# A change to a kernel

A Trainium2 kernel in Tile. Each change is traced through the code before it is run; then its result is given, and at the end why.

## The inputs

From the reference program:

~~~python
D_MODEL = 1024
BATCH = 1
SEQ = 512
DEPTH = 2
HEAD_DIM = 64
D_MIX = D_MODEL
HA = (D_MIX // 2) // (2 * HEAD_DIM)
HB = (D_MIX // 4) // HEAD_DIM
HC = (D_MIX // 4) // HEAD_DIM
WA = HA * 2 * HEAD_DIM
WB = HB * HEAD_DIM
WC = HC * HEAD_DIM
ROT_DIM = HEAD_DIM // 4
ROPE_THETA = 500000.0
Q_BLOCK = 128
LN_EPS = 1e-5
SUBLN_EPS = 1e-5
DEEPNORM_ALPHA = (2 * DEPTH) ** 0.25
DEEPNORM_BETA = (8 * DEPTH) ** -0.25
SPLIT_SIZES = (WA, WA, WA, WA, WB, WB, WB, HB, WB, WC, WC, WC, WC)
VALUE_SEGMENTS = (2, 6, 11)
D_IN = sum(SPLIT_SIZES)
SPLIT_POINTS = tuple(int(v) for v in np.cumsum(SPLIT_SIZES)[:-1])
DEPTH_2 = 1
A_HEADS = 4
A_HEAD_DIM = 128
IDX_HEADS = 8
IDX_DIM = 64
TOPK_MAX = 256
B_HEADS = 4
B_KEY_DIM = 128
B_VAL_DIM = 128
B_CHUNK = 64
C_HEADS = 4
C_Q_RANK = 384
C_KV_RANK = 256
C_NOPE = 128
C_ROPE = 64
C_V = 128
ROPE_THETA_2 = 10000.0
REL_BUCKETS = 32
REL_MAX_DIST = 128
D_FF = -(-8 * D_MODEL // (3 * 256)) * 256
QBLOCK = 128
EPS = 1e-6
N_BRANCH = 3
def setup_inputs(seed=0):
    out = dict(first_inputs(seed))
    for name, value in second_inputs(seed + 1).items():
        if name != "x":
            out[name + "_2"] = value
    return out
def setup_inputs(seed=0):
    import zlib
    import numpy as np
    out = dict(_drawn_inputs(seed))
    spreads = {}
    factors = {'b_forget': 51.825,
     'lambda_q1': 4.075,
     'lambda_q2': 3.062,
     'lambda_k2': 4.246,
     'subln_g': 8.0,
     'mla_q_norm_2': 8.0,
     'mla_kv_norm_2': 8.0,
     'hgrn_out_norm_2': 8.0,
     'attn_norm_2': 4.074,
     'ffn_norm_2': 5.291}
    for name, (base, spread) in spreads.items():
        noise = np.random.default_rng([zlib.crc32(name.encode()), seed]).standard_normal(out[name].shape)
        drawn = base * np.exp(spread * noise) if base else spread * noise
        out[name] = __import__('jax').numpy.asarray(drawn.astype(out[name].dtype))
    for name, factor in factors.items():
        out[name] = (out[name] * factor).astype(out[name].dtype)
    return out
~~~

## The kernel

This version passes the check below. Parts that the changes do not touch are left out, as marked.

~~~python
import math
from itertools import islice
from contextlib import ExitStack, nullcontext
import numpy as np
import concourse.bass as bass
import concourse.tile as tile
from concourse import mybir
from concourse.masks import make_identity
F32 = mybir.dt.float32
F32R = mybir.dt.float32r
BF16 = mybir.dt.bfloat16
I32 = mybir.dt.int32
U32 = mybir.dt.uint32
AF = mybir.ActivationFunctionType
ALU = mybir.AluOpType
AX = mybir.AxisListType
PSUM = bass.MemoryType.PSUM
DRAM = bass.MemoryType.DRAM
P = 128
S = 512
NT = S // P
D = 1024
KD = D // P
NEG = -1e30
HP = 3000
RATES = [2, 2.5, 3, 1.5, 0.7, 8, 2, 1.5, 1.5, 2]
self_end = object()
class Net:
    def __init__(self, ctx, tc, a, out):
        self.ctx, self.tc, self.nc, self.a, self.out = ctx, tc, tc.nc, a, out
        pool = lambda name, bufs=1, **k: ctx.enter_context(tc.tile_pool(name=name, bufs=bufs, **k))
        self.cp = pool("const")
        self.sb = pool("sb")
        self.pool = None
        self.ps = pool("ps", space=PSUM)
        self.dr = pool("dr", space=DRAM)
        self.n = 0
        self.bounds = None
        self.setup()
    def nm(self, s):
        self.n += 1
        return f"{s}_{self.n}"
    def t(self, tag, shape, bufs=None, dt=F32):
        return self.sb.tile(shape, dt, name=self.nm(tag), tag=tag, bufs=bufs)
    def u(self, tag, shape, bufs, dt=F32):
        return self.phase.tile(shape, dt, name=self.nm(tag), tag=tag, bufs=bufs)
    def tp(self, name, side):
        return self.tc.tile_pool(name=name, bufs=1, side=side, reuse_waits="tile")
    def tk(self, shape=None):
        return self.tok.tile(shape or [P, D], F32, name=self.nm("tok"), tag="tok", bufs=self.ntok)
    def slot(self, dt=F32, shape=None):
        return self.u("t2k", shape or [P, S], self.nslot, dt)
    def wa(self, shape=None, dt=F32):
        return self.u("wa", shape or [P, S], self.na, dt)
    def wp(self, shape=None, dt=F32):
        return self.wpool.tile(shape or [P, S], dt, name=self.nm("wp"), tag="wp", bufs=self.npw)
    def p(self, tag, shape=None, dt=F32):
        bufs = self.PS[tag]
        return self.ps.tile(shape or [P, 512], dt, name=self.nm(tag), tag=tag, bufs=bufs)
    PS = {"pj": 3, "s": 3, "tr": 1, "pv": 1}
    @staticmethod
    def merge(main, side, lag, rate):
        due = 0.0
        live = True
        for n, _ in enumerate(main):
            if n >= lag:
                due += rate
            while live and due >= 1.0:
                due -= 1.0
                live = next(side, self_end) is not self_end
        return side
    @staticmethod
    def merging(main, side, rate):
        due = 0.0
        for _ in main:
            due += rate
            while due >= 1.0:
                due -= 1.0
                next(side, None)
            yield
    @staticmethod
    def weave(*gens):
        gens = list(gens)
        while gens:
            for g in list(gens):
                if next(g, self_end) is self_end:
                    gens.remove(g)
                else:
                    yield
    def after(self, inst, other):
        if other is not None:
            self.tc.add_manual_dep(inst.ins, other.ins.name, mybir.DependencyInfo(mybir.DependencyClass.NoSync, mybir.DependencyReason.DATA), reason="issue order")
    def exp_ln(self, before, act):
        x = self.nc.scalar.preload_act_table_set("natural_log_exp_and_others")
        self.after(x, before)
        self.after(act, x)
    def lag(self):
        return self.tc.high_priority(-1000)
    def ahead(self, gen):
        while True:
            with self.tc.high_priority(HP):
                end = next(gen, self_end) is self_end
            if end:
                return
            yield
    @staticmethod
    def run_all(*gens):
        for g in gens:
            for _ in g:
                pass
    def c(self, name, shape, dt=F32):
        return self.cp.tile(shape, dt, name=name, tag=name)
# ... lines 113 to 130 left out
    def weights(self, parts, n, kt=KD, pool=None, later=False):
        nc = self.nc
        def flat(tag, bufs, dt=F32, k=kt):
            m = 1056 if dt == F32 else 2112
            return self.t(tag, [P, m], bufs, dt)[:, :k * n].rearrange("p (k n) -> p k n", k=k)
        if pool:
            hi, lo = (pool.tile([P, kt, n], F32R, name=self.nm(tag), tag=tag, bufs=1) for tag in ("bhi", "blo"))
# ... lines 138 to 157 left out
        def make(act, dve):
            for k, raw in raws:
                self.after(nc.scalar.copy(hi[:, k], raw), act)
                self.after(nc.vector.tensor_sub(lo[:, k], raw, hi[:, k]), dve)
            return hi, lo
        return make if later else (hi, lo)
    def mm3(self, out, wh, wl, xh, xl, nk, start=True, stop=True):
        nc = self.nc
        for k in range(nk):
            nc.tensor.matmul(out, lhsT=wh(k), rhs=xh(k), start=start and k == 0, stop=False)
            nc.tensor.matmul(out, lhsT=wh(k), rhs=xl(k), start=False, stop=False)
            nc.tensor.matmul(out, lhsT=wl(k), rhs=xh(k), start=False, stop=stop and k == nk - 1)
    def proj_t(self, w, c, hT, q=slice(0, S)):
        ps = self.p("pj")[:, q]
        self.mm3(ps, lambda k: w[0][:, k, c:c + P], lambda k: w[1][:, k, c:c + P],
                 lambda k: hT[0][:, k, q], lambda k: hT[1][:, k, q], KD)
        return ps
    def proj_n(self, w, n, hT, t, nk=KD):
        ps = self.p("pj")
        q = slice(t * P, (t + 1) * P)
        self.mm3(ps[:, :n], lambda k: hT[0][:, k, q], lambda k: hT[1][:, k, q],
                 lambda k: w[0][:, k, :], lambda k: w[1][:, k, :], nk)
        return ps[:, :n]
# ... lines 181 to 208 left out
    def root(self, y, s, n, eps, x):
        nc = self.nc
        ln = nc.scalar.activation(y, s, AF.Ln, scale=1.0 / n, bias=self.eps[eps])
        self.after(ln, self.table)
        nc.scalar.activation(y, y, AF.Exp, scale=-0.5)
        nc.vector.tensor_scalar(x, s, -0.5 / n, -0.5 * eps, op0=ALU.mult, op1=ALU.add)
        nc.vector.scalar_tensor_tensor(x, y, x, y, op0=ALU.mult, op1=ALU.mult)
        nc.vector.scalar_tensor_tensor(y, x, 1.5, y, op0=ALU.add, op1=ALU.mult)
    def roots(self, before=None):
        self.table = self.nc.scalar.preload_act_table_set("natural_log_exp_and_others")
        self.after(self.table, before)
    def bcast(self, name, src, n):
        tl = self.tk([P, n])
        self.nc.scalar.dma_start(tl, src.rearrange("(o n) -> o n", o=1).broadcast_to([P, n]))
        return tl
    def split_half(self, hT, t, half, x, tags=("tr", "s")):
        nc = self.nc
        pt = self.p(tags[half], [P, 4, P])
        for j in range(4):
            nc.tensor.transpose(pt[:, j, :], x[:, j * P:(j + 1) * P], self.ident)
        ks = slice(half * 4, half * 4 + 4)
        hi = hT[0][:, ks, t * P:(t + 1) * P]
        lo = hT[1][:, ks, t * P:(t + 1) * P]
        self.last_split = nc.scalar.copy(hi, pt), nc.vector.tensor_sub(lo, pt, hi)
    def split_x(self, hT, t, x, *tags):
        for half in range(2):
            self.split_half(hT, t, half, x[:, half * S:(half + 1) * S], *tags)
    def ln_stats(self):
        return self.t("ln_st", [P, 6], 5)
    def layernorm(self, x, g, b, eps, mv, sums=True):
        nc = self.nc
        if sums:
# ... lines 241 to 251 left out
    def pipe(self, *stages, ahead=False):
        for t in range(NT + len(stages) - 1):
            for s, f in enumerate(stages):
                if 0 <= t - s < NT:
                    with self.tc.high_priority(HP * (1 + NT - t + s)) if ahead else nullcontext():
                        f(t - s)
    def new_hT(self):
        return (self.t("hTh", [P, KD, S], 1, F32R), self.t("hTl", [P, KD, S], 1, F32R))
# ... lines 260 to 272 left out
    def block1(self):
        nc, a = self.nc, self.a
        hres = self.dr.tile([P, NT, D], F32, name="hres")
# ... lines 276 to 288 left out
    def values(self, l, hT, w=None, pool=None):
# ... lines 290 to 294 left out
        if l:
            later = self.weights(self.src1(l, "cv"), 256, later=True)
        wc = None
        def step(t):
            nonlocal wc
            if l and not t:
                wc = later(*self.last_split)
            ps = self.proj_n(w, 260, hT, t)
            nc.scalar.copy(v[t][:, 512:768], ps[:, 0:256])
            nc.vector.tensor_add(lf[:, t, 0:4], ps[:, 256:260], self.bfb[:, l, :])
            if l:
                nc.scalar.copy(v[t][:, 768:1024], self.proj_n(wc, 256, hT, t))
        return step
    def start(self, hT):
# ... lines 309 to 311 left out
        def load(t):
            nc.sync.dma_start(xs[t], a["x"][0, t * P:(t + 1) * P, :])
        gb = self.tok.tile([16, P], F32, name="gb8", tag="gb8")
# ... lines 315 to 320 left out
        for j, r in enumerate((g, b)):
            for k in range(8):
                nc.tensor.matmul(r[k // 4][:, k % 4 * P:k % 4 * P + P], lhsT=self.ident[:16, 8 * j + k:8 * j + k + 1].broadcast_to([16, P]),
                                 rhs=gb, start=True, stop=True)
        def norm(t):
            if t:
# ... lines 327 to 334 left out
            else:
                bs = self.tok.tile([P, 2, 6], F32, name="ln_b", tag="ln_b")
# ... lines 337 to 361 left out
    def small1(self, pool):
        nc, a = self.nc, self.a
        lam = self.c("lam", [P, 2])
        for l in range(2):
            e = self.t("lam_e", [P, 2], 2)
            for j in range(2):
                u = pool.tile([P, 64], F32, name=self.nm("lam_u"), tag="lam", bufs=2)
                v = pool.tile([P, 64], F32, name=self.nm("lam_v"), tag="lam", bufs=2)
# ... lines 370 to 385 left out
    def tokens(self, wide, hT, evac, ws=None):
        ws = ws or [(self.weights(src, n), n) for src, n in wide]
        for t in range(NT):
            for c, (w, n) in enumerate(ws):
                evac(c, t, self.proj_n(w, n, hT, t))
                yield
    def tiles(self, w, hT, evac, n=2):
        for c in range(n):
            evac(c, self.proj_t(w, c * P, hT))
            yield
    def src1(self, l, name, c=0, n=256):
        o = 0
        for nme, k in zip("aq ak av ag bq bk bv bf bg cq ck cv cg".split(),
                          (512, 512, 512, 512, 256, 256, 256, 4, 256, 256, 256, 256, 256)):
            if nme == name:
                return self.a["w_in"][l][:, o + c:o + c + n]
            o += k
    def layer1(self, l, hT, post, nxt):
# ... lines 404 to 408 left out
        def vals(c0, *parts):
            def ev(c, t, ps):
                nc.scalar.copy(v[t][:, c0 + 256 * c:c0 + 256 * c + 256], ps)
            return self.tokens([(src(*p), p[2]) for p in parts], hT, ev)
        early = lambda dt=F32R: self.u("t2k", [P, S], 12, dt)
        late = lambda dt=F32R: self.late.tile([P, S], dt, name=self.nm("lt"), tag="lt", bufs=12)
        lists = {k: [] for k in ("bq", "bk", "cq", "ck", "aq", "ak")}
        gates = {}
        def qk(name, form, slot, c0=0, scale=1.0):
            w = self.weights(src(name, c0), 256)
            def ev(c, ps):
                if name[0] == "a":
                    q, sh = self.wp(), self.wp()
                    nc.vector.stream_shuffle(sh, ps, [(p + 8) % 16 if p < 16 else p for p in range(32)])
                    nc.vector.tensor_mul(q, ps, self.rope_a[:, 0, :])
                    nc.vector.tensor_mul(sh, sh, self.rope_a[:, 1, :])
                    nc.vector.tensor_add(q, q, sh)
                    ps = q
                lists[name].append(form(ps, scale, slot))
            return self.tiles(w, hT, ev)
        def gate(name, c0, k0):
            w = self.weights(src(name, c0), 256)
            def ev(c, ps):
                g = gates[k0 + c] = (self.sub if k0 < 4 else self.gpool).tile([P, S], F32, name=self.nm("g"), tag="g", bufs=4)
                nc.scalar.activation(g, ps, AF.Tanh, scale=0.5)
                nc.vector.scalar_tensor_tensor(g, g, 1.0, ps, op0=ALU.add, op1=ALU.mult)
            return self.tiles(w, hT, ev)
        def main(*parts):
            for f, *args in parts:
                yield from f(*args)
        oo, wait, last = {}, [], []
        def out_bc(k, hh, pv, scale):
            r = slice(hh * 64, hh * 64 + 64)
            g = gates[k][r]
            if scale == 1.0:
                nc.vector.tensor_mul(g, pv[r], g)
            else:
                nc.vector.scalar_tensor_tensor(g, pv[r], scale, g, op0=ALU.mult, op1=ALU.mult)
            if hh:
                finish(k, gates[k])
        def finish(k=None, o=None):
            if k is not None:
                wait.append((k, o))
            while last and wait:
                k, o = wait.pop(0)
                oo[k] = self.split(o, end if k in (2, 3) else early)
        def end(dt):
            return self.tok.tile([P, S], dt, name=self.nm("ox"), tag="ox", bufs=4)
        def out_a(h, pt):
            nc.vector.scalar_tensor_tensor(gates[h], pt, self.gsub[:, l:l + 1], gates[h], op0=ALU.mult, op1=ALU.mult)
            finish(h, gates[h])
        scale = 64 ** -0.5
        rb, rc, ra, rg = RATES[:4]
        with self.tp(f"att{l}", "right") as self.sub:
            with self.tp(f"att{l}g", "right") as self.gpool:
# ... lines 464 to 478 left out
                with self.tp(f"att{l}c", "right") as self.cpool:
# ... lines 480 to 488 left out
                    self.run_all(side)
                last.append(True)
                finish()
            with self.tp(f"bnd{l}", "right") as self.tok:
# ... lines 493 to 499 left out
                def most():
                    W = a["w_out"][l]
# ... lines 502 to 519 left out
                for x, name in ((gl, "ln_g"), (bl, "ln_b")):
                    y = gbp.tile([P, D], F32, name=self.nm(name), tag="gb", bufs=2)
# ... lines 522 to 524 left out
                def rest(t):
                    q = slice(t * P, (t + 1) * P)
                    st = sts[t] = self.ln_stats()
                    for half in range(2):
                        c = slice(half * S, (half + 1) * S)
                        ps = self.p("pj")
                        self.mm3(ps, lambda k: oo[2 + k][0][:, q], lambda k: oo[2 + k][1][:, q],
                                 lambda k: w[0][:, k, c], lambda k: w[1][:, k, c], 2)
                        nc.vector.scalar_tensor_tensor(res[t][:, c], ps, 1.0, res[t][:, c], op0=ALU.mult, op1=ALU.add,
                                                       accum_out=st[:, half:half + 1])
                def norm(t):
                    self.layernorm(res[t], gl, bl, 1e-5, sts[t])
                    nc.sync.dma_start(self.hres[:, t, :], res[t])
# ... lines 538 to 542 left out
                for t in range(1, NT):
                    rest(t)
                self.pipe(*tail, ahead=True)
                left.close()
    def out_tokens(self, W, xh, xl, order, evac):
        for cs in ((0,), (1,), (2, 3)):
            ws = [self.weights(W[:, c * 256:(c + 1) * 256], 256) for c in cs]
            for t in range(NT):
                q = slice(t * P, (t + 1) * P)
                for c, w in zip(cs, ws):
                    ps = self.p("pj")[:, :256]
                    self.mm3(ps, lambda k: xh[k][:, q], lambda k: xl[k][:, q],
                             lambda k: w[0][:, order[k], :], lambda k: w[1][:, order[k], :], 8)
                    evac(c, t, ps)
                    yield
    def stack(self, x, scale, slot):
        nc = self.nc
        res = []
        for r in (0, 64):
            own, rest = slice(r, r + 64), slice(64 - r, 128 - r)
            t = slot()
            nc.scalar.mul(t[own], x[own], scale)
            nc.vector.scalar_tensor_tensor(t[rest], x[own], scale, t[own], op0=ALU.mult, op1=ALU.subtract)
            res.append(t)
        return res
    def twice(self, x, scale, slot):
        nc = self.nc
        res = [slot() for _ in range(4)]
        for t, u, r in zip(res, res[2:], (0, 64)):
            own, rest = slice(r, r + 64), slice(64 - r, 128 - r)
            nc.scalar.mul(t[own], x[own], scale)
            nc.vector.scalar_tensor_tensor(u[own], x[own], scale, t[own], op0=ALU.mult, op1=ALU.subtract)
            nc.vector.tensor_copy(t[rest], t[own])
            nc.gpsimd.tensor_copy(u[rest], u[own])
        return res
    def dots(self, sc, stacked, twice, hh, rows, cols, stop=False):
        nc = self.nc
        nc.tensor.matmul(sc, lhsT=stacked[:, rows], rhs=twice[hh][:, cols], start=True, stop=False)
        return nc.tensor.matmul(sc, lhsT=stacked[:, rows], rhs=twice[2 + hh][:, cols], start=False, stop=stop)
    def masked(self, p, sc, w, least, mask=None):
        self.nc.vector.tensor_tensor_reduce(p[:, :w], sc[:, :w], self.maskw[:, S - w:] if mask is None else mask, scale=1.0,
                                            scalar=3e38, op0=ALU.add, op1=ALU.min, accum_out=least)
    def transpose_to(self, dst, src, n, after=None):
        nc = self.nc
        pt = self.p("tr", [P, 4, P])
        with self.lag():
            for j in range(n):
                x = nc.tensor.transpose(pt[:, j, :], src[:, j * P:(j + 1) * P], self.ident)
                if j == 0:
                    self.after(x, after)
        nc.scalar.copy(dst[:, :n, :], pt[:, :n, :])
        return x
    def att_b(self, bq, bk, v, lf, out, slot):
# ... lines 596 to 614 left out
        C, cu = self.sub.tile([P, S], F32R, name=self.nm("g"), tag="g", bufs=4), cum[0:16]
# ... lines 616 to 624 left out
        for pr in range(2):
            vv = lambda k, c=512 + pr * P: v[k][:, c:c + P]
            for hh in range(2):
                h = pr * 2 + hh
                pv = self.p("pv")
                for i in range(NT):
# ... lines 631 to 634 left out
                    self.dots(sc[:, :n], bq[pr][hh], bk[pr], hh, qi, slice(0, n))
                    scored = nc.tensor.matmul(sc[:, :n], lhsT=self.pick[:, h, :], rhs=C[:, :n], start=False, stop=True)
                    st = self.t("st", [P, 4], 6)
                    p = self.wa()
                    self.masked(p, sc, w, st[:, 1:2])
                    nc.scalar.activation(p[:, :w], p[:, :w], AF.Exp, bias=st[:, 1:2], scale=-1.0, accum_out=st[:, 2:3])
                    self.softmax(p, st, 0.5, w)
                    self.step(steps, scored, p, i, pv[:, qi], vv,
                              done=(lambda pr=pr, hh=hh, pv=pv: out(4 + pr, hh, pv, 1.0)) if i == NT - 1 else None)
                    yield
        steps.end()
        yield
    def att_c(self, cq, ck, v, out):
        nc = self.nc
        co = [768, 384, 128, 0]
        def front(pr, hh):
            z = self.cpool.tile([P, 1280], F32, name=self.nm("cz"), tag="cz", bufs=2)
            hi, lo = (self.cpool.tile([P, 128 + 1280], F32R, name=self.nm(t), tag=t, bufs=1) for t in ("ch", "cl"))
            for x in (hi, lo):
                nc.gpsimd.memset(x[:, :128].bitcast(F32), 0.0)
            for ks in ((3, 2), (1,), (0,)):
                for k in ks:
                    w = S - k * P
                    sc = self.p("s")
                    d = max(256 - w, 0)
                    self.dots(sc[:, :d + w], ck[pr][hh], cq[pr], hh, slice(k * P, (k + 1) * P), slice(S - w - d, S), stop=True)
                    last = nc.vector.tensor_add(z[:, co[k]:co[k] + w], sc[:, d:d + w], self.maskc[:, :w])
                c = slice(co[ks[0]], co[ks[-1]] + w)
                n = c.stop - c.start
                e = self.sub.tile([P, S], F32, name=self.nm("g"), tag="g", bufs=4)[:, :n]
# ... lines 665 to 675 left out
        def sums(pr, hh, z, hi, lo):
            for k in range(NT - 1, -1, -1):
# ... lines 678 to 687 left out
                def put(after, k=k, p=p, w=w):
                    if k == NT - 1:
                        pvs[pr] = self.p("pv")
                    pv = pvs[pr]
                    vv = v[k][:, 768 + pr * P:896 + pr * P]
                    with self.lag():
                        x = nc.tensor.matmul(pv[:, k * P:(k + 1) * P], lhsT=vv, rhs=p[:, :P], start=k == NT - 1, stop=False)
                        if after:
                            self.after(x, after)
                        if k < NT - 1:
                            nc.tensor.matmul(pv[:, (k + 1) * P:], lhsT=vv, rhs=p[:, P:], start=False, stop=k == 0)
                    if k == 0:
                        out(6 + pr, hh, pv, 0.5)
# ... lines 701 to 711 left out
    def att_a(self, heads, aq, ak, v, nlam, out):
        nc = self.nc
        steps = Steps(self)
        for h in heads:
            pv = self.p("pv", [P, 4, P])
            def end(h=h, pv=pv):
                o = self.wa([P, 4, P])
                ms = self.t("ams", [P, 16], 2)
                self.rms_part(pv, ms, 0, o)
                steps.ends.append(lambda after: self.run_all(self.rms_done(ms, [o], 1e-5, lambda _, pt: out(h, pt), after)))
            for i in range(NT):
# ... lines 723 to 729 left out
                for j in range(2):
                    scored = self.dots(sc[j][:, :n], aq[h][j], ak[h], j, qi, slice(0, n), stop=True)
                    self.masked(p[j], sc[j], w, st[:, 2 + j:3 + j])
                for j in range(2):
# ... lines 734 to 737 left out
                nc.vector.scalar_tensor_tensor(p[0][:, :w], p[0][:, :w], st2[:, 2:3], p[1][:, :w], op0=ALU.mult, op1=ALU.add)
                self.step(steps, scored, p[0], i, pv[:, i, :], lambda k, h=h: v[k][:, h * P:(h + 1) * P], swap=True,
                          done=end if i == NT - 1 else None)
                yield
        steps.end()
        yield
    def rms_scale(self, ms, n, nq, eng=None):
        nc = self.nc
        if nq > 1:
            nc.vector.reduce_sum(ms[:, 4:5], ms[:, 0:nq], axis=AX.X)
        s = ms[:, 4:5] if nq > 1 else ms[:, 0:1]
        nc.vector.tensor_scalar(ms[:, 5:6], s, 0.5 / n, 0.5e-6, op0=ALU.mult, op1=ALU.add)
        self.rsqrt(ms[:, 6:7], ms[:, 5:6], 1, eng)
    def scaled(self, out, x, ms, g):
        self.nc.vector.scalar_tensor_tensor(out, x, ms[:, 6:7], g, op0=ALU.mult, op1=ALU.mult)
    def squares(self, x, n, ms, c):
        sq = self.wa()
        self.nc.scalar.activation(sq[:, :n], x, AF.Square, accum_out=ms[:, c:c + 1])
    def rms_sums(self):
        return self.t("rm_s", [P, 8], 5)
# ... lines 758 to 775 left out
        def put(t, x):
            for half in range(2):
                self.split_half(hN, t, half, xn[t][half])
# ... lines 779 to 805 left out
    def bias2(self, pool):
        nc, a = self.nc, self.a
        self.bias = [self.dr.tile([P, 4, (i + 1) * P], F32, name=f"bias{i}") for i in range(NT)]
        slot = lambda dt=F32, shape=None: pool.tile(shape or [P, S], dt, name=self.nm("bt"), tag="bt", bufs=6)
        hot = lambda: pool.tile([P, S], F32R, name=self.nm("bh"), tag="bh", bufs=2)
        rows = self.dr.tile([256, 4, S], F32, name="t5rows")
# ... lines 812 to 825 left out
        ps = self.p("s")
        nc.tensor.matmul(ps[:4], lhsT=rb, rhs=oh[:32], start=True, stop=True)
        nc.scalar.mul(oh[:4], ps[:4], -1.0)
        tab = self.dr.tile([4, S], F32, name="t5tab")
# ... lines 830 to 832 left out
        yield
        def part(src, op, arg, out):
            k = slot(I32)[:, :src.shape[1]]
            nc.vector.tensor_single_scalar(k, src, arg, op=op)
            nc.vector.tensor_copy(out, k)
            return out
        m = part(pi, ALU.bitwise_and, 255, slot())
        ok = [hot() for _ in range(2)]
        for j in range(2):
# ... lines 842 to 845 left out
        for h in range(4):
            raw = pool.tile([P, 2, 256], F32, name=self.nm("bo"), tag="bo", bufs=3)
# ... lines 848 to 858 left out
            yield
        ka = part(pi, ALU.arith_shift_right, 7, slot())
        kr = part(pi, ALU.bitwise_and, 127, slot())
        qf = self.t("b_qf", [P, 2, NT], 1)
        qa = part(qi[:, 0], ALU.arith_shift_right, 7, qf[:, 0])
        qr = part(qi[:, 0], ALU.bitwise_and, 127, qf[:, 1])
        near, side = [], []
        for i in range(NT):
# ... lines 867 to 872 left out
            s = pool.tile([P, w], BF16, name=self.nm("b_s"), tag=f"b_s{i}")
            n = pool.tile([P, w], F32, name=self.nm("b_n"), tag=f"b_n{i}")
# ... lines 875 to 880 left out
        for i in range(NT):
            w = (i + 1) * P
            ps = pool.tile([P, 4 * S], F32, name=self.nm("bq"), tag="bq")
            nc.gpsimd.indirect_dma_start(out=ps, out_offset=None, in_=rows.rearrange("r h k -> r (h k)"),
                                         in_offset=bass.IndirectOffsetOnAxis(ap=qi[:, 2, i:i + 1].bitcast(U32), axis=0))
            for h in range(4):
                o = pool.tile([P, S], F32, name=self.nm("bo"), tag="bo", bufs=3)[:, :w]
                nc.vector.tensor_scalar(o, side[i], te[:, 1, h:h + 1], te[:, 0, h:h + 1], op0=ALU.mult, op1=ALU.add)
                nc.vector.copy_predicated(o, near[i].bitcast(U32), ps[:, h * S:h * S + w])
                nc.gpsimd.dma_start(self.bias[i][:, h, :], o)
                yield
    def softmax(self, p, st, half, width):
        self.nc.vector.reciprocal(st[:, 3:4], st[:, 2:3])
        self.nc.vector.tensor_scalar(p[:, :width], p[:, :width], st[:, 3:4], half, op0=ALU.mult, op1=ALU.mult)
    def step(self, steps, scored, p, i, out, v, swap=False, done=None):
        pt = []
        def turn(after):
            pt.append(self.wa([P, 4, P]))
            return self.transpose_to(pt[0], p, i + 1, after)
        def put(after):
            with self.lag():
                for k in range(i + 1):
                    l, r = (pt[0][:, k, :], v(k)) if swap else (v(k), pt[0][:, k, :])
                    x = self.nc.tensor.matmul(out, lhsT=l, rhs=r, start=k == 0, stop=k == i)
                    if k == 0:
                        self.after(x, after)
            if done:
                done()
        steps.step(scored, turn, put)
    def split(self, src, slot=None):
        hi, lo = ((slot or self.slot)(F32R) for _ in range(2))
        self.last_copy = self.nc.scalar.copy(hi, src)
        self.nc.vector.tensor_sub(lo, src, hi)
        return hi, lo
    def col2(self, name, c, n):
        o = c
        for nme, k in zip("aq ak av iq ik iw bq bf bi bg cq ckv ckpe gate".split(),
                          (512, 128, 128, 512, 64, 8, 512, 512, 512, 512, 384, 256, 64, 3072)):
            if nme == name:
                return self.a["w_in_2"][0][:, o:o + n]
            o += k
    def begin2(self, hT, place):
# ... lines 923 to 927 left out
        self.bi = pool.tile([P, NT, S], F32, name="bi", tag="bi")
        self.iw = self.u("iw", [P, NT, 8], 1)
        ws = [self.weights(self.col2("bi", 0, 256), 256, pool=place),
              self.weights([(0, 0, self.col2("bi", 256, 256)), (0, 256, self.col2("iw", 0, 8))], 264, later=True)]
        def step(t):
            if not t:
                ws[1] = ws[1](*self.last_split)
            self.nc.scalar.copy(self.bi[:, t, 0:256], self.proj_n(ws[0], 256, hT, t))
            ps = self.proj_n(ws[1], 264, hT, t)
            self.nc.scalar.copy(self.bi[:, t, 256:512], ps[:, :256])
            self.nc.scalar.mul(self.iw[:, t, :], ps[:, 256:264], (64 ** -0.5) * (8 ** -0.5))
        return step
    def attention2(self, hT):
        nc, a, tc = self.nc, self.a, self.tc
        col = self.col2
        def plist(name, c0, res, scale=1.0):
            def ev(c, ps):
                q = self.slot()
                nc.scalar.mul(q, ps, scale)
                res.append(q)
            return self.tiles(self.weights(col(name, c0, 256), 256), hT, ev)
        def main(*parts):
            for f, *args in parts:
                yield from f(*args)
        self.last2 = self.ctx2.enter_context(self.tp("ph2x", "right"))
        av = self.last2.tile([P, NT, P], F32, name="av", tag="av")
        iw = self.iw
        ob = [None] * 4
        with self.tp("ph2a", "right") as self.sub:
            hg = Hgrn(self, hT, col)
            qT = []
            self.run_all(main((hg.forget, 0), (plist, "bq", 0, qT, P ** -0.5),
                              (hg.forget, 2), (plist, "bq", 256, qT, P ** -0.5)))
            ik, kpr, ak = [], [], []
            def first():
# ... lines 963 to 978 left out
            def index(pr):
                iq = []
                yield from self.tiles(self.weights(col("iq", pr * P, 256), 256), hT,
                                      lambda c, ps: iq.append(self.stack(ps, 1.0, lambda: self.slot(F32R))))
                for c in range(2):
                    yield from self.scores(iq[c], pr + c, ik, iw, sc)
            sc, gs = [None] * NT, []
            mix = hg.mix(qT)
            m = main((first,), (index, 0), (index, 2), (hg.gate, 0, gs), (hg.gate, 2, gs))
            self.merge(m, mix, 0, RATES[4])
# ... lines 989 to 995 left out
        with self.tp("ph2m", "left") as mid:
            self.wpool = mid
            mslot = lambda dt=F32: mid.tile([P, S], dt, name=self.nm("ms"), tag="ms", bufs=6)
            vc = [self.slot() for _ in range(NT)]
            with self.tp("ph2b", "right") as self.sub:
# ... lines 1001 to 1005 left out
                tab = self.sub.tile([P, 2, S], F32, name="tab", tag="tab")
                self.tables2(tab)
                self.run_all(main((plist, "aq", 0, aq, -P ** -0.5), (plist, "aq", 256, aq, -P ** -0.5)))
                self.run_all(low.second(qn, qp, kn, vc, tab, mslot))
                kpe = self.rope2_apply(kpr, 64, tab, self.slot())
                kpe = kpe, self.slot()
# ... lines 1012 to 1015 left out
            mx = [mxp.tile([P, S], F32, name=f"mx{c}", tag="mx", bufs=8) for c in range(8)]
            with self.tp("ph2d", "right") as self.sub:
                oc = [tuple(self.sub.tile([P, S], F32R, name=self.nm("oc"), tag="oc", bufs=8) for _ in range(2)) for _ in range(4)]
                mla = self.weave(self.ahead(self.mla(qn, qp, kn, kpe, vc, oc)), topk)
                self.merge(self.up(1, ob, "w_up_b_2", hT, col, mx, True), mla, 0, RATES[5])
                self.run_all(mla)
                oa = [(self.slot(F32R), self.slot(F32R)) for _ in range(4)]
# ... lines 1023 to 1029 left out
        last = lambda dt: self.tok.tile([P, S], dt, name=self.nm("rx"), tag="rx", bufs=2)
# ... lines 1031 to 1039 left out
        def ev_o(c, t, ps):
            rc = xs[t][:, c * 256:(c + 1) * 256]
            nc.vector.tensor_add(rc, rc, ps)
            self.squares(rc, 256, sums[t], c)
            if c == 3:
                nc.sync.dma_start(self.hres[:, t, :], xs[t])
                post[0](t, xs[t], sums[t])
                post[1](t, xs[t])
# ... lines 1048 to 1072 left out
    def rope2_apply(self, x, n, tab, q):
        nc = self.nc
        sw = self.wp()
        for b in range(0, n, 64):
            nc.scalar.copy(sw[b:b + 32], x[b + 32:b + 64])
            nc.scalar.copy(sw[b + 32:b + 64], x[b:b + 32])
        nc.vector.tensor_mul(q[:n], x[:n], tab[:n, 0, :])
        nc.vector.tensor_mul(sw[:n], sw[:n], tab[:n, 1, :])
        nc.vector.tensor_add(q[:n], q[:n], sw[:n])
        return q
    def scores(self, iq, pr, ik, iw, res):
        nc = self.nc
        for i in range(1, NT):
            w = (i + 1) * P
            if pr == 0:
                res[i] = self.last2.tile([P, w], F32, name=f"ixs{i}", tag=f"ixs{i}")
            sc = res[i]
            for hh in range(2):
                h = 2 * pr + hh
                ps = self.p("s")[:, :w]
                self.dots(ps, iq[hh], ik, hh, slice(i * P, w), slice(0, w), stop=True)
                rl = self.wa()
                nc.scalar.activation(rl[:, :w], ps, AF.Relu)
# ... lines 1096 to 1103 left out
    def topk(self, scores, res):
        nc = self.nc
        for i in range(1, NT):
            sc = scores[i]
            for r in range(16):
                m8 = self.t("ixm", [P, 8], 4)
                nc.vector.max(m8, sc)
                nc.vector.match_replace(sc, m8, sc, -3e38)
                yield
            res[i] = self.last2.tile([P, (i + 1) * P], BF16, name=f"ixk{i}", tag=f"ixk{i}")
            nc.vector.tensor_scalar(res[i], sc, -2.9e38, -NEG, op0=ALU.is_gt, op1=ALU.mult)
    def split_heads(self, out, qi, pv):
        for h in range(4):
            oh, ol = out[h]
            self.nc.scalar.copy(oh[:, qi], pv[:, h, :])
            self.nc.vector.tensor_sub(ol[:, qi], pv[:, h, :], oh[:, qi])
    def dsa(self, aq, ak, av, mb, out):
        nc = self.nc
        steps = Steps(self)
        for i in range(NT):
# ... lines 1124 to 1126 left out
            for h in range(4):
                bs = self.sub.tile([P, S], F32, name=self.nm("bs"), tag="bs", bufs=4)
                nc.sync.dma_start(bs[:, :w], self.bias[i][:, h, :])
                sc = self.p("s")
                nc.gpsimd.tensor_add(bs[:, :w], bs[:, :w], mb[i] if i else self.maskw[:, S - P:])
                scored = nc.tensor.matmul(sc[:, :w], lhsT=aq[h][:, qi], rhs=ak[:, :w], start=True, stop=True)
                st = self.t("st", [P, 4], 6)
                p = self.wa()
# ... lines 1135 to 1141 left out
    def mla(self, qn, qp, kn, kpe, vc, out):
        nc = self.nc
        steps = Steps(self)
        for i in range(NT):
# ... lines 1146 to 1148 left out
            for h in range(4):
                sc = self.p("s")
                nc.tensor.matmul(sc[:, :w], lhsT=qn[h][:, qi], rhs=kn[h][:, :w], start=True, stop=False)
                scored = nc.tensor.matmul(sc[:, :w], lhsT=qp[h // 2][:, qi], rhs=kpe[h % 2][:, :w], start=False, stop=True)
                st = self.t("st", [P, 4], 6)
                p = self.wa()
# ... lines 1155 to 1161 left out
    def rms_part(self, pv, ms, h, o):
        nc = self.nc
        nc.scalar.copy(o, pv)
        sq = self.wa([P, 4, P])
        nc.vector.tensor_mul(sq, o, o)
        nc.vector.reduce_sum(ms[:, 4 * h:4 * h + 4], sq, axis=AX.X)
    def rms_done(self, ms, os, eps, out, after=None):
# ... lines 1169 to 1183 left out
    def ffn(self, hT):
        nc, a = self.nc, self.a
        NF = 22
# ... lines 1187 to 1233 left out
    def run(self):
        self.ph1, self.ctx2 = ExitStack(), ExitStack()
        with self.ctx2:
            self.wpool = self.phase = self.ph1.enter_context(self.tp("ph1", "left"))
            self.na, self.npw = 6, 2
            hT = self.attention2(self.block1())
        with self.tp("ph3", "left") as self.phase:
            self.wpool = self.tok = self.phase
            self.nslot, self.ntok, self.na, self.npw = 44, 5, 2, 2
            self.ffn(hT)
class Steps:
    def __init__(self, net):
        self.net, self.turns, self.puts, self.ends = net, [], [], []
        self.scored = self.turned = None
    def step(self, scored, turn, put):
        self.scored = scored
        self.turns.append((turn, put))
        if len(self.turns) > 1:
            self.turn()
    def turn(self):
        turn, put = self.turns.pop(0)
        ends, self.ends = self.ends, []
        self.turned = turn(self.scored)
        self.scored = None
        for f in ends:
            f(self.turned)
        self.puts.append(put)
        if len(self.puts) > 1:
            self.puts.pop(0)(self.turned)
    def end(self):
        while self.turns:
            self.turn()
        while self.puts:
            self.puts.pop(0)(None)
        while self.ends:
            self.ends.pop(0)(None)
class Low:
    def __init__(self, net, hT, col):
        self.net, self.nc = net, net.nc
        nc, a = net.nc, net.a
        sub = net.sub
        self.tq = [sub.tile([P, 640], F32, name=net.nm("tq"), tag="tq", bufs=4) for _ in range(NT)]
        self.g = {}
        for n, name in ((384, "mla_q_norm_2"), (256, "mla_kv_norm_2")):
            g = self.g[n] = sub.tile([P, n], F32, name=name, tag=name)
            nc.scalar.dma_start(g, a[name][0].rearrange("(o n) -> o n", o=1).broadcast_to([P, n]))
        lw = lambda k: [[sub.tile([P, S], F32R, name=net.nm("lr"), tag="lr", bufs=10) for _ in range(k)] for _ in range(2)]
        self.cq, self.cv = lw(3), lw(2)
    def norm(self, t, c, n, dst):
        net, nc = self.net, self.nc
        x = self.tq[t][:, c:c + n]
        ms = net.rms_sums()
        net.squares(x, n, ms, 0)
        net.rms_scale(ms, n, 1, net.nc.scalar)
        net.scaled(x, x, ms, self.g[n])
        pt = net.p("tr", [P, 4, P])
        for j in range(n // P):
            nc.tensor.transpose(pt[:, j, :], x[:, j * P:(j + 1) * P], net.ident)
        for j in range(n // P):
            hi, lo = (d[j][:, t * P:(t + 1) * P] for d in dst)
            nc.scalar.copy(hi, pt[:, j, :])
            nc.vector.tensor_sub(lo, pt[:, j, :], hi)
    def ev_q(self, av):
        def ev(c, t, ps):
            if c == 0:
                self.nc.scalar.copy(self.tq[t][:, 0:256], ps)
            else:
                self.nc.scalar.copy(self.tq[t][:, 256:384], ps[:, :P])
                self.nc.scalar.copy(av[:, t, :], ps[:, P:256])
                self.norm(t, 0, 384, self.cq)
        return ev
    def ev_kv(self, c, t, ps):
        self.nc.scalar.copy(self.tq[t][:, 384:640], ps)
        self.norm(t, 384, 256, self.cv)
    def proj(self, w, c, x, k):
        ps = self.net.p("pj")
        self.net.mm3(ps, lambda j: w[0][:, j, c:c + P], lambda j: w[1][:, j, c:c + P],
                     lambda j: x[0][j], lambda j: x[1][j], k)
        return ps
    def second(self, qn, qp, kn, vc, tab, mslot):
        net, nc, a = self.net, self.nc, self.net.a
        qb, kvb = a["mla_w_qb_2"][0], a["mla_w_kvb_2"][0]
        w = net.weights([(0, h * P, qb[:, h * 192:h * 192 + 128]) for h in range(4)], 512, 3)
        for h in range(4):
            q = net.slot()
            nc.scalar.mul(q, self.proj(w, h * P, self.cq, 3), -192 ** -0.5)
            qn.append(q)
            yield
        w = net.weights([(0, h * 64, qb[:, h * 192 + 128:h * 192 + 192]) for h in range(4)], 256, 3)
        for h2 in range(2):
            raw = net.wp()
            nc.scalar.mul(raw, self.proj(w, h2 * P, self.cq, 3), -192 ** -0.5)
            qp.append(net.rope2_apply(raw, P, tab, mslot()))
            yield
        w = net.weights(kvb, 1024, 2)
        for h in range(4):
            k = mslot()
            nc.scalar.copy(k, self.proj(w, h * 256, self.cv, 2))
            kn.append(k)
            yield
        for t in range(NT):
            ps = net.p("pj")
            q = slice(t * P, (t + 1) * P)
            wv = [x.rearrange("p k (h c) -> p k h c", h=4)[:, :, :, 128:256] for x in w]
            net.mm3(ps, lambda k: self.cv[0][k][:, q], lambda k: self.cv[1][k][:, q],
                    lambda k: wv[0][:, k], lambda k: wv[1][:, k], 2)
            nc.scalar.copy(vc[t], ps)
            yield
class Hgrn:
    def __init__(self, net, hT, col):
        self.net, self.nc, self.hT, self.col = net, net.nc, hT, col
        nc, a = net.nc, net.a
        self.la, self.l1, self.kc, self.gb = net.bounds
        self.lev = net.sub.tile([P, 9, P], F32R, name="lev", tag="lev")
        nc.gpsimd.dma_start(self.lev, a["c_lev"])
        self.lmask = net.sub.tile([P, 8, P], F32, name="lmask", tag="lmask")
        self.am = [net.sub.tile([P, 4, P], F32, name=f"am{j}", tag=f"am{j}") for j in range(2)]
        for x in self.am:
            nc.gpsimd.memset(x, 0.0)
        nc.gpsimd.dma_start(self.lmask, a["c_lmask"])
        self.bi = net.bi
        self.f = net.sub.tile([P, 4, S], F32, name="hf", tag="hf")
        self.kT = []
    def w(self, tag, shape, bufs, dt=F32):
        return self.net.sub.tile(shape, dt, name=self.net.nm(tag), tag=tag, bufs=bufs)
    def E(self):
        return self.w("E", [P, 9, P], 3)
    def forget(self, hp):
        net, nc, kc = self.net, self.nc, self.kc
        f = self.f[:, hp:hp + 2]
        def ev(c, ps):
            h = hp + c
            nc.scalar.copy(f[:, c], ps)
            k = net.slot()
            nc.scalar.activation(k, ps, AF.Tanh, scale=0.5)
            self.last = nc.vector.tensor_scalar(k, k, kc[:, 4 + h:5 + h], kc[:, h:h + 1], op0=ALU.mult, op1=ALU.add)
            self.kT.append(k)
        yield from net.tiles(net.weights(self.col("bf", hp * P, 256), 256), self.hT, ev)
        g = self.E()[:, :8].rearrange("p (h x) t -> p h (x t)", h=2)
        bc = lambda x: x[:, hp:hp + 2].rearrange("p (h o) -> p h o", o=1).broadcast_to([P, 2, S])
        net.exp_ln(self.last, nc.scalar.activation(g, f, AF.Abs))
        nc.scalar.activation(g, g, AF.Exp, scale=-1.0)
        nc.scalar.activation(g, g, AF.Ln, bias=1.0)
        nc.vector.scalar_tensor_tensor(f, f, 0.0, g, op0=ALU.min, op1=ALU.subtract)
        nc.vector.tensor_add(f, f, bc(self.l1))
        nc.vector.tensor_sub(g, f, bc(self.la))
        nc.scalar.activation(g, g, AF.Abs)
        nc.scalar.activation(g, g, AF.Exp, scale=-1.0)
        nc.scalar.activation(g, g, AF.Ln, bias=1.0)
        nc.vector.tensor_max(f, f, bc(self.la))
        nc.vector.tensor_add(f, f, g)
    def mix(self, qT):
        net, nc = self.net, self.nc
        kT, lev, lmask = self.kT, self.lev, self.lmask
        st = [None] * 4
        self.os = [net.slot(shape=[P, 4, P]) for _ in range(4)]
        bq = lambda x, ti, n: x[:, ti].rearrange("p (o t) -> p o t", o=1).broadcast_to([P, n, P])
        pvs = {}
        def logs(i, hp):
            ti = slice(i * P, (i + 1) * P)
            pt = net.p("tr", [P, 4, P])[:, 0:2]
            for h in range(2):
                nc.tensor.transpose(pt[:, h, :], self.f[:, hp + h, ti], net.ident)
            fh, fl = (self.w(t, [P, 2, P], 2, F32R) for t in ("fh", "fl"))
            nc.scalar.copy(fh, pt)
            nc.vector.tensor_sub(fl, pt, fh)
            return fh, fl
        def decays(i, h, fh, fl):
            ti = slice(i * P, (i + 1) * P)
            E = self.E()
            for c in range(0, 9, 3):
                ps = net.p("s", [P, 4, P])[:, :3, :]
                nc.tensor.matmul(ps, lhsT=fh[:, h % 2, :], rhs=lev[:, c:c + 3, :], start=True, stop=False)
                nc.tensor.matmul(ps, lhsT=fl[:, h % 2, :], rhs=lev[:, c:c + 3, :], start=False, stop=True)
                nc.scalar.activation(E[:, c:c + 3, :], ps, AF.Exp)
            yk = self.w("yk", [P, 7, P], 2)
            nc.vector.tensor_mul(yk, E[:, :7, :], bq(kT[h], ti, 7))
            kd = dec = None
            if i < NT - 1:
                kd = self.w("kd", [P, 2, P], 2)
                dec = net.t("hdec", [P, 1], 4)
                nc.vector.tensor_mul(kd[:, 0, :], E[:, 8, :], kT[h][:, ti])
                nc.vector.tensor_copy(dec, E[:, 7, 127:128])
            nc.vector.tensor_mul(E[:, :8, :], E[:, :8, :], bq(qT[h], ti, 8))
            return E, yk, kd, dec
        def mixed(i, h, E, yk, kd, dec):
            ti = slice(i * P, (i + 1) * P)
            am = self.am[(i * 4 + h) % 2]
            for c in (0, 4):
                ps = net.p("s", [P, 4, P])
                for l in range(4):
                    if c + l < 7:
                        nc.tensor.matmul(ps[:, l, :], lhsT=yk[:, c + l, :], rhs=E[:, c + l, :], start=True, stop=True)
                    else:
                        nc.tensor.matmul(ps[:, l, :], lhsT=kT[h][:, ti], rhs=qT[h][:, ti], start=True, stop=True)
                nc.vector.copy_predicated(am, lmask[:, c:c + 4, :].bitcast(U32), ps)
            y = self.w("ay", [P, 2, P], 1)
            z = self.w("az", [P, 1, P], 3)
            nc.vector.tensor_add(y, am[:, 0:2], am[:, 2:4])
            nc.vector.tensor_add(z[:, 0], y[:, 0], y[:, 1])
            return i, h, E, z, kd, dec
        def put(i, h, E, am, kd, dec):
            if h == 0:
                pvs[i] = net.p("pv", [P, 4, P])
            pv = pvs[i]
            vv = self.bi[:, i, h * P:(h + 1) * P]
            nc.tensor.matmul(pv[:, h, :], lhsT=am[:, 0], rhs=vv, start=True, stop=i == 0)
            if i > 0:
                nc.tensor.matmul(pv[:, h, :], lhsT=E[:, 7, :], rhs=st[h], start=False, stop=True)
            if i < NT - 1:
                p2 = net.p("tr", [P, 4, P])
                nc.tensor.transpose(p2[:, 0, :], kd[:, 0, :], net.ident)
                nc.scalar.copy(kd[:, 1, :], p2[:, 0, :])
                p3 = p2[:, 1, :]
                nc.tensor.matmul(p3, lhsT=kd[:, 1, :], rhs=vv, start=True, stop=True)
                new = self.w("hst", [P, P], 5)
                if i == 0:
                    nc.vector.tensor_copy(new, p3)
                else:
                    nc.vector.scalar_tensor_tensor(new, st[h], dec, p3, op0=ALU.mult, op1=ALU.add)
                st[h] = new
            if h == 3:
                for j in range(4):
                    nc.scalar.copy(self.os[j][:, i], pv[:, j])
        held = prods = None
        f = logs(0, 0)
        for i in range(NT):
            for h in range(4):
                if h % 2 == 0:
                    g = f
                d = decays(i, h, *g)
                if held:
                    m = mixed(*held)
                    if prods:
                        put(*prods)
                    prods = m
                held = (i, h) + d
                if h % 2 == 0 and (i, h) < (NT - 1, 2):
                    f = logs(i + h // 2, 2 - h)
                yield
        m = mixed(*held)
        put(*prods)
        put(*m)
        yield
    def gate(self, hp, gs):
        net, nc = self.net, self.nc
        def ev(c, ps):
            g = net.slot()
            nc.scalar.activation(g, ps, AF.Tanh, scale=0.5)
            nc.vector.scalar_tensor_tensor(g, g, 1.0, ps, op0=ALU.add, op1=ALU.mult)
            gs.append(g)
        return net.tiles(net.weights(self.col("bg", hp * P, 256), 256), self.hT, ev)
    def done(self, gs, out):
        net, nc = self.net, self.nc
        ms = net.t("ams", [P, 32], 2)
        for h in range(4):
            sq = net.wa([P, 4, P])
            nc.vector.tensor_mul(sq, self.os[h], self.os[h])
            nc.vector.reduce_sum(ms[:, 4 * h:4 * h + 4], sq, axis=AX.X)
        def fin(h, pt):
            nc.vector.scalar_tensor_tensor(gs[h], pt, self.gb, gs[h], op0=ALU.mult, op1=ALU.mult)
            out[h] = net.split(gs[h])
        net.run_all(net.rms_done(ms, self.os, 1e-6, fin))
T5_THR = [0, 1, 2, 3, 4, 5, 6, 7, 8, 9, 10, 11, 12, 13, 14, 15, 16, 19, 21, 24, 27, 31, 35, 40, 46, 52, 59, 67, 77, 87,
          99, 113]
def constants():
    inv = (500000.0 ** (-np.arange(0, 16, 2, dtype=np.float64) / 16)).astype(np.float32)
    ang = np.arange(S, dtype=np.float32)[:, None] * inv[None, :]
    cos, sin = np.cos(ang).astype(np.float32), np.sin(ang).astype(np.float32)
    ra = np.zeros((P, 2, S), np.float32)
    ra[:, 0, :] = 1.0
    for p in range(P):
        d = p % 64
        if d < 8:
            ra[p, 0], ra[p, 1] = cos[:, d], -sin[:, d]
        elif d < 16:
            ra[p, 0], ra[p, 1] = cos[:, d - 8], sin[:, d - 8]
    inv2 = (10000.0 ** (-np.arange(0, 64, 2, dtype=np.float64) / 64)).astype(np.float32)
    ci = np.zeros((P, 2), np.float32)
    for p in range(P):
# ... lines 1514 to 1537 left out
_INS = ['x', 'ln_in_g', 'ln_in_b', 'w_in', 'b_forget', 'lambda_q1', 'lambda_k1', 'lambda_q2', 'lambda_k2', 'subln_g',
# ... lines 1539 to 1541 left out
def kernel(**inputs):
# ... lines 1543 to 1546 left out
    for name, v in [(n, inputs[n]) for n in _INS] + list(constants().items()):
        v = np.ascontiguousarray(v)
        arrays[f"in_{name}_dram"] = v
        a[name] = nc.dram_tensor(f"in_{name}_dram", v.shape, mybir.dt.from_np(v.dtype), kind="ExternalInput").ap()
    out = nc.dram_tensor("out_0_dram", (1, S, D), F32, kind="ExternalOutput").ap()
# ... lines 1552 to 1557 left out
~~~

## The check

Each version is built for the chip and then run in the instruction-level simulator with its race detector on. The run must end, and the outputs must be finite and agree with the reference within bounds. A version can fail by a data race, a semaphore race, a deadlock, NaN or inf, wrong values, a read of memory that it has not written, or a refusal by the build. The simulator fills memory that was never written with NaN and refuses most reads of bytes that still belong to an earlier tile. Tile gives a tile its slot at its first write; tiles of one tag take their slots in the order in which the code first writes them, while other ready work may be reordered; a deadlock over slots is found when the kernel is built.

## Change 1, to the kernel above

~~~diff
--- before.py
+++ after.py
@@ -1423,7 +1423,8 @@
                 ps = net.p("s", [P, 4, P])
                 for l in range(4):
                     if c + l < 7:
-                        nc.tensor.matmul(ps[:, l, :], lhsT=yk[:, c + l, :], rhs=E[:, c + l, :], start=True, stop=True)
+                        second = lambda x, h=1 << c + l: x.rearrange("p (b x h) -> p b x h", x=2, h=h)[:, :, 1, :]
+                        nc.tensor.matmul(second(ps[:, l, :]), lhsT=yk[:, c + l, :], rhs=second(E[:, c + l, :]), start=True, stop=True)
                     else:
                         nc.tensor.matmul(ps[:, l, :], lhsT=kT[h][:, ti], rhs=qT[h][:, ti], start=True, stop=True)
                 nc.vector.copy_predicated(am, lmask[:, c:c + 4, :].bitcast(U32), ps)
~~~

### Trace

1. The single hunk is in `Hgrn.mix.mixed`. For `c + l < 7` the matmul's output `ps[:, l, :]` and moving operand `E[:, c + l, :]` become `second(...)`, a view `p (b x h) -> p b x h` with `x=2`, `h=1 << c + l`, index 1 of `x`. It touches PSUM tag "s" (tile `[P, 4, P]`), tag "E", and what `copy_predicated(am, lmask..., ps)` later reads. `lhsT`, the flags, pools and the level 7 branch are unchanged.

2. Shapes. `+` binds tighter than `<<`, so h = 2^(c+l), and b = 128/(2h).
 - Level 0: h=1, b=64, columns 1, 3, ..., 127.
 - Level 1: h=2, b=32, columns 2-3, 6-7, ...
 - Level 3: h=8, b=8, columns 8-15, 24-31, ...
 - Level 6: h=64, b=1, columns 64-127.
 Each view has 64 elements per partition on both sides, in the same order. Output column j still comes from `E` column j, so the written columns hold the same values as before.

3. Is each new operand legal? Dim 0 stays the 128 partitions, and later steps stay inside a 128-element row. The output is fp32 in PSUM, 4-byte aligned, and lies inside one bank: the tile is 4 x 128 x 4 = 2048 bytes. The Trainium skill, "PSUM — Partial Sum Buffer", says a strided output sets written-bits only on the columns it addresses and that a non-contiguous pattern slows the matmul. It treats such outputs as running. The kernel also passes a strided `rhs` in `Low.second` (`wv`). No printed line shows a refusal.

4. Do the written-bits matter? Every matmul into `ps` has `start=True, stop=True`. Each one clears the bank's bits and overwrites its own columns. Nothing accumulates, so no sum picks up stale data.

5. Who writes the bytes of `ps` before the first read? `ps = net.p("s", [P, 4, P])` is a new tile on every trip, one of `PS["s"] = 3` slots.
 - c=0: levels 0 to 3 each write 64 of 128 columns, 256 of 512 in all. Column 0 of every `ps[:, l, :]` is unwritten.
 - c=4: levels 4, 5 and 6 write 64 columns each. The `else` branch writes all 128 of `ps[:, 3, :]`. That gives 320 of 512.
 `start=True` clears bits, not data, so the other columns are not zeroed. No memset of `ps` was added.

6. The reader is `nc.vector.copy_predicated(am, lmask[:, c:c + 4, :].bitcast(U32), ps)`. Its data operand is the whole tile, all 512 columns on 128 partitions. The predicate selects what is stored in `am`, but the access pattern of `ps` is not narrowed. The read therefore covers the 256 columns that this tile never wrote.

7. What do those bytes hold on the first trip? At i=0, h=0, `held` is None and `decays(0, 0)` allocates three "s" tiles. At h=1, `decays(0, 1)` allocates three more. Each of them is written over `[:, :3, :]`, columns 0 to 383. Then `mixed(0, 0, ...)` takes the next "s" tile for c=0. With three slots, its bank was last held by an earlier "s" tile, from `decays`. Column 0 of `ps[:, 0, :]` still belongs to that earlier tile. The simulator refuses such a read.

8. The middle and last trips are the same. `mixed(1, 3)` and the final `mixed(*held)` for (3, 3) each allocate two fresh "s" tiles and write 256 and 320 of their columns. The fault does not depend on the schedule, and the first call already meets it.

9. Would the values be wrong apart from that read? That depends on whether `lmask` is zero on the first half of each 2h block. `c_lmask` is built in `constants`, whose deciding lines are left out. If the mask is zero there, `am` would be unchanged. Otherwise stale numbers would enter `am`. Either outcome comes after the read in step 6.

10. Ordering and slots. No instruction, tile or tag is added or removed. The four matmuls per tile still write `ps`, and the `copy_predicated` still depends on them. The release of `E` still follows its readers in `mixed` and `put`. Space is unchanged, and no new wait cycle arises.

11. Weighing. The certain fault is the full-tile read of `ps` in the first `mixed` call, where half the columns still hold an earlier "s" tile's data. A refusal of the strided matmul output at build time would come earlier, but no printed line or stated rule calls for it. A pass would need the simulator to check only the elements that the predicate selects, and the mask to exclude every unwritten column. The forecast is a refused read of stale PSUM bytes at `copy_predicated`.

Verdict before the run: it reads memory that it has not written, or goes out of bounds (chance of passing: 17 in 100).

### Result

The version read memory that it had not written, or went out of bounds.

~~~text
RuntimeError: Attempt to read data for psum tensor s_1388_7774 (id: 451) accessed memory that's potentially conflicting with
  - s_1296_7029 (line 59, 
~~~

## Trying a fix

Steps 5 to 7 found this: psum tensor s_1388_7774 is the "s" tile that `copy_predicated` reads whole, and s_1296_7029 an earlier tile; the message is cut after "(line 59,". The repair must read only written columns, which keeps the narrowed matmuls and needs no filler writes.

~~~diff
--- before.py
+++ after.py
@@ -1428,5 +1428,7 @@
                     else:
                         nc.tensor.matmul(ps[:, l, :], lhsT=kT[h][:, ti], rhs=qT[h][:, ti], start=True, stop=True)
-                nc.vector.copy_predicated(am, lmask[:, c:c + 4, :].bitcast(U32), ps)
+                for l in range(4):
+                    cut = lambda x, h=1 << c + l: x.rearrange("p (b x h) -> p b x h", x=2, h=h)[:, :, 1, :] if h < P else x
+                    nc.vector.copy_predicated(cut(am[:, l, :]), cut(lmask[:, c + l, :].bitcast(U32)), cut(ps[:, l, :]))
             y = self.w("ay", [P, 2, P], 1)
             z = self.w("az", [P, 1, P], 3)
~~~

Each level's copy now names exactly the 64 columns its matmul wrote, and level 7 keeps all 128, so no stale PSUM byte is read. `am` keeps its initial zeros elsewhere, right if the left-out mask is zero there, as is likely. Copies rise from 2 to 8 per call, with no new tile. The remaining risks are that mask and the build's handling of a predicated copy with stepped views; a pass is the likelier outcome. Chance of passing: 83 in 100.

The patched version passed the check.

The pass confirms that `copy_predicated` reading only written columns removes the refusal, and that the build takes predicated copies over stepped views; the patched version was not run on a chip. The patch cures the refused read and keeps the narrowed matmuls, giving up one copy per tile for four. If `lmask` is zero on the skipped columns, change 1 would store the same values in `am`, and the patch then only removes reads that the check refuses. That `lmask` is zero on the skipped columns was a stated guess, which the agreeing outputs support but do not print. No other printed place needs mending.

## Why change 1 failed

The deciding rule is the check's stated one: most reads of bytes that still belong to an earlier tile are refused. Before the change the four matmuls wrote `ps[:, l, :]` whole, so the full-tile copy was safe.

On a chip (not run) the stale bytes matter only where `lmask` is set on unwritten columns. The lines that build `c_lmask` are left out, so harm is not settled.

The trace in hindsight. Steps 5 and 6 decided it and hold. The message names neither the reading instruction nor the call. The patch changes only the copies and passes, which bears out `copy_predicated` as the reader; that it was the first `mixed` call, as step 7 has it, remains likely. Step 9 rested on left-out lines of `constants` and said so.

The result settles both doubts of step 11. The build accepted the strided matmul output, and the refusal came in spite of the predicate, likely because the simulator checks the whole source pattern. Step 9's question about `lmask` is answered only indirectly: the patched version copies the second halves alone for levels 0 to 6 and agrees with the reference. No run showed a second fault.

To carry over. When a change narrows a write to part of a tile that is allocated anew on each trip, compare all that is written to the tile before each read with the access pattern of that read. A predicate on `copy_predicated` does not narrow the pattern of its source.
